# A change to a kernel

A Trainium2 kernel in Tile for eight cores. Each change is traced through the code before it is run; then its result is given, and at the end why.

## The inputs

From the reference program:

~~~python
D_MODEL = 1024
BATCH = 1
SEQ = 2048
DEPTH = 1
N_MEM = 256
MIX_WIDTH = D_MODEL
CONV_WIDTH = MIX_WIDTH // 2
CONV_GROUPS = 8
CONV_K = 3
GLA_HEADS = 4
GLA_DV = (MIX_WIDTH - CONV_WIDTH) // GLA_HEADS
GLA_DK = GLA_DV // 2
GLA_K_TOTAL = GLA_HEADS * GLA_DK
GLA_V_TOTAL = GLA_HEADS * GLA_DV
GLA_LOWRANK = 16
GLA_GATE_NORM = 16.0
GLA_CHUNK = 64
XA_HEADS = 4
XA_HEAD_DIM = D_MODEL // XA_HEADS
D_FF = 4 * D_MODEL
EPS = 1e-6
SPLITS = [CONV_WIDTH, CONV_WIDTH, CONV_WIDTH,
          GLA_K_TOTAL, GLA_K_TOTAL, GLA_V_TOTAL, GLA_V_TOTAL,
          GLA_LOWRANK, GLA_LOWRANK]
W_IN_COLS = int(sum(SPLITS))
kernel_name = "hybrid_conv_gla_memxattn_encoder_block"
_drawn_inputs = setup_float32
def setup_float32(seed: int = 0) -> dict:
    key = jax.random.key(0)
    ks = jax.random.split(key, 24)
    L, D = DEPTH, D_MODEL
    nrm = lambda k, shape, fan_in: jax.random.normal(k, shape, jnp.float32) * (fan_in ** -0.5)
    gain = lambda k, shape: 1.0 + 0.01 * jax.random.normal(k, shape, jnp.float32)
    bias = lambda k, shape: 0.1 * jax.random.normal(k, shape, jnp.float32)
    return {
        "x": jax.random.normal(ks[0], (BATCH, SEQ, D), jnp.float32),
        "mem": jax.random.normal(ks[1], (BATCH, N_MEM, D), jnp.float32),
        "mix_norm": gain(ks[2], (L, D)),
        "w_in": nrm(ks[3], (L, D, W_IN_COLS), D),
        "conv_w": nrm(ks[4], (L, CONV_K, CONV_WIDTH), CONV_K),
        "conv_norm": gain(ks[5], (L, CONV_WIDTH)),
        "w_af": nrm(ks[6], (L, GLA_LOWRANK, GLA_K_TOTAL), GLA_LOWRANK),
        "b_af": bias(ks[7], (L, GLA_K_TOTAL)),
        "w_ab": nrm(ks[8], (L, GLA_LOWRANK, GLA_K_TOTAL), GLA_LOWRANK),
        "b_ab": bias(ks[9], (L, GLA_K_TOTAL)),
        "gla_norm": gain(ks[10], (L, GLA_DV)),
        "w_out": nrm(ks[11], (L, MIX_WIDTH, D), MIX_WIDTH),
        "xa_norm": gain(ks[12], (L, D)),
        "mem_norm": gain(ks[13], (L, D)),
        "w_xq": nrm(ks[14], (L, D, D), D),
        "w_xkv": nrm(ks[15], (L, D, 2 * D), D),
        "w_xo": nrm(ks[16], (L, D, D), D),
        "mlp_norm": gain(ks[17], (L, D)),
        "w_up": nrm(ks[18], (L, D, D_FF), D),
        "w_down": nrm(ks[19], (L, D_FF, D), D_FF),
        "final_norm": gain(ks[20], (D,)),
    }
def setup_float32(seed=0):
    import zlib
    import numpy as np
    out = dict(_drawn_inputs(seed))
    spreads = {}
    factors = {'mix_norm': 4.293,
     'conv_norm': 8.0,
     'b_af': 5.133,
     'b_ab': 4.993,
     'gla_norm': 8.0,
     'xa_norm': 8.0,
     'mem_norm': 8.0,
     'mlp_norm': 7.247,
     'final_norm': 5.925}
    for name, (base, spread) in spreads.items():
        noise = np.random.default_rng([zlib.crc32(name.encode()), seed]).standard_normal(out[name].shape)
        drawn = base * np.exp(spread * noise) if base else spread * noise
        out[name] = __import__('jax').numpy.asarray(drawn.astype(out[name].dtype))
    for name, factor in factors.items():
        out[name] = (out[name] * factor).astype(out[name].dtype)
    return out
def setup_inputs():
    return {k: jnp.asarray(v).astype(jnp.bfloat16) for k, v in setup_float32(0).items()}
~~~

## The kernel

This version passes the check below. Parts that the changes do not touch are left out, as marked.

~~~python
import numpy as np
import concourse.bass as bass
import concourse.tile as tile
from concourse import mybir
from concourse.libnrt import PhysicalAddress, get_dma_mask_from_physical, logical_to_physical_core_id
BF = mybir.dt.bfloat16
F32 = mybir.dt.float32
FH = mybir.dt.float16
AF = mybir.ActivationFunctionType
OP = mybir.AluOpType
AX = mybir.AxisListType
ET = mybir.EngineType
EPS = 1e-6
NENG = 8
GROUPS = [list(range(8))]
def input_shard_spec():
    r = ("core_a", "core_b", "hbm")
    return {
        "x": (None, r, None),
        "w_xkv": (None, None, r),
        "w_xq": (None, r, None),
        "w_xo": (None, None, r),
    }
def bcast(ap, n):
    return ap.unsqueeze(len(ap.shape)).to_broadcast(list(ap.shape) + [n])
def kernel(tc, ins, outs):
    nc = tc.nc
    V, S, G, PE = nc.vector, nc.scalar, nc.gpsimd, nc.tensor
# ... lines 29 to 55 left out
    W = {k: ins[k][0].rearrange("(k p) n -> p k n", p=128)
         for k in ("w_in", "w_out", "w_xkv", "w_xo", "w_up", "w_down")}
    from contextlib import ExitStack
    with ExitStack() as es:
        cst = es.enter_context(tc.tile_pool(name="cst", bufs=1))
        wp = es.enter_context(tc.tile_pool(name="wp", bufs=6))
        big = es.enter_context(tc.tile_pool(name="big", bufs=1))
        wk = es.enter_context(tc.tile_pool(name="wk", bufs=2))
        ps = es.enter_context(tc.tile_pool(name="ps", bufs=8, space=bass.MemoryType.PSUM))
        es.enter_context(tc.manual_schedule(engines={ET.PE, ET.Activation, ET.DVE, ET.Pool, ET.SP}))
        def psum(shape, dt=F32, name="bank"):
            return ps.tile(shape, dt, tag="bank", name=name)
        xt = big.tile([128, 2, 1024], BF, tag="k4", bufs=8, name="xt")
        ck = cst.tile([128, 898], mybir.dt.uint16, name="ck")
        S.preload_act_table_set("natural_log_exp_and_others")
        idh = ck[:, 0:128].bitcast(FH)
        ident, ones, blk1 = (ck[:, i * 128:i * 128 + 128].bitcast(BF) for i in (1, 2, 3))
        maskt = ck[:, 512:640]
        cum = [ck[:, 640 + dd * 128:768 + dd * 128].bitcast(FH) for dd in range(2)]
        halves = ck[:, 896:898].bitcast(FH)
        for b in range(2):
            nc.sync.dma_start(out=xt[:, b, :], in_=x[b * 128:b * 128 + 128, :])
        nc.sync.dma_start(out=ck[:], in_=t_cst[:])
        prow = cst.tile([8, 128], BF, name="prow")
        prow2 = cst.tile([24, 128], BF, name="prow2")
        prow3 = cst.tile([25, 128], BF, name="prow3")
        def rows(ap1d):
            return ap1d.rearrange("(k p) -> k p", p=128)
        S.dma_start(out=prow[0:8, :], in_=rows(ins["mix_norm"][0]))
        wab = cst.tile([33, 512], BF, name="wab")
        V.memset(wab[:], 0.0)
        epst = cst.tile([128, 1], F32, name="epst")
        V.memset(epst[:], EPS)
        lnst = cst.tile([128, 1], F32, name="lnst")
        V.memset(lnst[:], -float(np.log(16.0)))
        S.dma_start(out=wab[0:16, 0:256], in_=ins["w_af"][0])
        S.dma_start(out=wab[16:32, 256:512], in_=ins["w_ab"][0])
        rallf = big.tile([128, 8, 264], F32, tag="k8a", name="rall")
        rall = rallf[:].bitcast(BF)
        kva = big.tile([128, 8, 512], FH, tag="k8b", name="kva")
        wqk = big.tile([128, 8, 1024], BF, tag="k16a", name="wqk")
        vwo = big.tile([128, 8, 8, 128], BF, name="vwo")
        halg = big.tile([128, 8, 16], FH, name="halg")
        ex = ExitStack()
        cc = ex.enter_context(tc.collective(replica_groups=GROUPS, shared_outs=[rallf[:], kva[:], halg[:], wqk[:], vwo[:]], sems=5))
        def share(dst, src, i):
            inc = cc.remote_dma_broadcast_einops(dst, src, remote_sem=cc.sems[i], repeat="R p f -> S p R f")
            cc.wait_inc(cc.sems[i], inc, acquire=[dst])
        off = 0
        G.dma_start(out=wab[32:33, 0:256], in_=ins["b_af"][0:1, :])
        G.dma_start(out=wab[32:33, 256:512], in_=ins["b_ab"][0:1, :])
        pmt = cst.tile([128, 48], F32, name="pmt")
        for nm, n in (("mem_norm", 8), ("conv_w", 12), ("conv_norm", 4), ("gla_norm", 1), ("xa_norm", 8), ("mlp_norm", 8), ("final_norm", 8)):
            src = ins[nm][0] if nm != "final_norm" else ins[nm][:]
            if nm == "conv_w":
                src = src.rearrange("j d -> (j d)")
            G.dma_start(out=prow2[off:off + n, :] if off < 24 else prow3[off - 24:off - 24 + n, :], in_=rows(src))
            off += n
            if nm == "conv_norm":
                G.dma_start(out=pmt[:], in_=t_pm[bass.ds(pid, 1), :, :].rearrange("a p f -> (a p) f"))
        def wchunk(key, k0, k1, c0, c1, eng=nc.sync):
            n = (k1 - k0) * (c1 - c0)
            t = wp.tile([128, n], BF, tag="w", name="w_" + key)
            v = t[:].rearrange("p (k n) -> p k n", k=k1 - k0)
            eng.dma_start(out=v, in_=W[key][:, k0:k1, c0:c1])
            return v
        wlr = cst.tile([128, 8, 32], BF, name="wlr")
        nc.sync.dma_start(out=wlr[:], in_=W["w_in"][:, :, 3072:3104])
        w_qk = wchunk("w_in", 0, 8, 1536, 2048)
        memt = big.tile([128, 2, 1024], BF, tag="k4", bufs=8, name="memt")
        nc.sync.dma_start(out=memt[:], in_=mem.rearrange("(b p) d -> p b d", p=128))
        w_v = wchunk("w_in", 0, 8, 2048, 2560)
        wkv = cst.tile([128, 8, 256], BF, name="wkv")
        wqs = big.tile([128, 1024], BF, name="wqs")
        wos = big.tile([128, 8, 128], BF, name="wos")
        cfk = cst.tile([128, 32], F32, name="cfk")
        V.memset(cfk[:], 1.0)
        V.memset(cfk[:, 0:32:8], 0.0)
        warm = cst.tile([128, 512], BF, name="warm")
        V.memset(warm[:], 0.0)
        pw = psum([128, 512])
        def warm_up(n):
            for i in range(n):
                PE.matmul(pw[:], lhsT=warm[:, 0:128], rhs=warm[:], start=True, stop=True)
        warm_up(9)
        gf = cst.tile([128, 64], F32, name="gf")
        g_mix, g_mem, g_conv, g_gla = gf[:, 0:8], gf[:, 12:20], gf[:, 32:36], gf[:, 36:37]
        g_xa, g_mlp, g_fin = gf[:, 37:45], gf[:, 45:53], gf[:, 53:61]
        def sumsq(xap, n, width, on_act):
            junk = wk.tile([128, 1024], BF, tag="w2k", name="junk", bufs=6)
            ss = wk.tile([128, 1], F32, tag="ss", name="ss", bufs=4)
            if on_act:
                S.activation(junk[:n, :width], xap, AF.Square, accum_out=ss[:n])
            else:
                V.scalar_tensor_tensor(junk[:n, :width], xap, 1.0, xap, OP.mult, OP.mult, accum_out=ss[:n])
            return ss
        def rstd(ss, n, width):
            S.activation(ss[:n], ss[:n], AF.Ln, scale=1.0 / width, bias=epst[:n])
            S.activation(ss[:n], ss[:n], AF.Exp, scale=-0.5)
        def trans_T(xs):
            pa_, pb_ = psum([128, 5, 128], FH), psum([128, 3, 128], FH)
            for k in range(8):
                PE.transpose(pa_[:, k, :] if k < 5 else pb_[:, k - 5, :], xs[:, k * 128:k * 128 + 128], idh)
            return pa_, pb_
        def evac_T(p, dst, g, n=5):
            V.tensor_tensor(dst[:, 0:n, :], p[0][:], bcast(g[:, 0:n], 128), OP.mult)
            for k in range(n, 8):
                S.activation(dst[:, k, :], p[1][:, k - n, :], AF.Copy, scale=g[:, k:k + 1])
        hT = big.tile([128, 8, 258], FH, tag="k4", bufs=8, name="hT")
        ss0 = sumsq(xt[:, 0, :], 128, 1024, True)
        ss1 = sumsq(xt[:, 1, :], 128, 1024, False)
        p_g = psum([128, 8], BF)
        PE.transpose(p_g[:], prow[:], ident[0:8, 0:8])
        p_gm = p_g
        payf = big.tile([128, 264], F32, name="pay")
        lr = big.tile([33, 256], BF, name="lr")
        V.memset(lr[32:33, :], 1.0)
        V.memset(payf[:, 260:264], 0.0)
        warm_up(2)
        rstd(ss0, 128, 1024)
        rstd(ss1, 128, 1024)
        xs_, px = [], []
        for b, ss in ((0, ss0), (1, ss1)):
            xs = wk.tile([128, 128], FH, tag="w1k", name="xs", bufs=8)
            V.tensor_scalar(xs[:], idh, ss[:], None, OP.mult)
            px.append([psum([128, n, 128]) for n in ((4, 4) if b == 0 else (4, 2, 2))])
            for k in range(8):
                PE.matmul(px[b][k // 4][:, k % 4, :] if b == 0 or k < 6 else px[b][2][:, k - 6, :], lhsT=xt[:, b, k * 128:k * 128 + 128],
                          rhs=xs[:], start=True, stop=True)
        warm_up(5)
        V.tensor_copy(gf[:, 0:8], p_gm[:])
        evac_T(px[0], hT[:, :, 1:129], g_mix, 4)
        V.tensor_tensor(hT[:, 0:4, 129:257], px[1][0][:], bcast(g_mix[:, 0:4], 128), OP.mult)
        V.tensor_tensor(hT[:, 4:6, 129:257], px[1][1][:], bcast(g_mix[:, 4:6], 128), OP.mult)
        for k in (6, 7):
            S.activation(hT[:, k, 129:257], px[1][2][:, k - 6, :], AF.Copy, scale=g_mix[:, k:k + 1])
        hal = big.tile([128, 8, 2], FH, name="hal")
        G.tensor_copy(hal[:], hT[:, :, 1:257:255])
        share(halg[:], hal[:].rearrange("p k s -> p (k s)"), 2)
        def proj(p_ap, w, c0, n, rhs, nk=8):
            for k in range(nk):
                PE.matmul(p_ap, lhsT=w[:, k, c0:c0 + n], rhs=rhs(k), start=(k == 0), stop=(k == nk - 1))
        own = lambda k: hT[:, k, 1:257]
        full = lambda k: hT[:, k, :]
        plr = psum([32, 256])
        proj(plr[:], wlr, 0, 32, own)
        S.copy(lr[0:32, :], plr[:])
        S.dma_start(out=wkv[:], in_=W["w_xkv"])
        w_cu = wchunk("w_in", 0, 8, 1024, 1536, S)
# ... lines 205 to 210 left out
        for b in range(2):
            PE.matmul(pz[b][:], lhsT=lr[:, b * 128:b * 128 + 128], rhs=wab[:], start=True, stop=True)
        gw = wp.tile([128, 4, 512], F32, tag="w", name="gw")
        la, mn = gw[:, 0:2, :], gw[:, 2:4, :]
        lah = big.tile([128, 2, 512], FH, tag="u2", name="lah")
        proj(pk[:, 1, :], w_qk, 384, 128, own)
        mss = [None, None]
        V.tensor_scalar(mn[:, 1, :], pz[1][:], 0.0, None, OP.min)
        S.activation(la[:, 0, :], pz[0][:], AF.Abs)
        V.tensor_scalar(mn[:, 0, :], pz[0][:], 0.0, None, OP.min)
        S.activation(la[:, 1, :], pz[1][:], AF.Abs)
        S.activation(la[:, 0, :], la[:, 0, :], AF.Exp, scale=-1.0)
        S.activation(la[:, 1, :], la[:, 1, :], AF.Exp, scale=-1.0)
        mss[0] = sumsq(memt[:, 0, :], 128, 1024, False)
        S.activation(la[:, 0, :], la[:, 0, :], AF.Ln, bias=1.0)
        S.activation(la[:, 1, :], la[:, 1, :], AF.Ln, bias=1.0)
        for b in range(2):
            V.tensor_tensor(lah[:, b, :], mn[:, b, :], la[:, b, :], OP.subtract)
        mss[1] = sumsq(memt[:, 1, :], 128, 1024, False)
        kT = big.tile([128, 2, 256], FH, name="kT")
        qT = big.tile([128, 2, 256], FH, name="qT")
        S.copy(kT[:], pk[:])
        pq = psum([128, 2, 256])
        for t in range(2):
            proj(pq[:, t, :], w_qk, t * 128, 128, own)
        vt = big.tile([128, 2, 512], FH, name="vt")
        pv_ = [psum([128, 512]) for b in range(2)]
        def vproj(b, k0, k1):
            for k in range(k0, k1):
                PE.matmul(pv_[b][:], lhsT=hT[:, k, 1 + b * 128:129 + b * 128], rhs=w_v[:, k, :], start=(k == 0), stop=(k == 7))
# ... lines 241 to 243 left out
        for dd in range(2):
            for t in range(2):
                for b in range(2):
                    fs = slice(dd * 256 + t * 128, dd * 256 + t * 128 + 128)
                    PE.matmul(ppc[dd][:, t * 2 + b, :], lhsT=lah[:, b, fs], rhs=cum[dd], start=True, stop=True)
                    PE.matmul(phs[:, dd * 4 + t * 2 + b, :], lhsT=lah[:, b, fs], rhs=halves, start=True, stop=True)
        ek = big.tile([128, 4, 256], F32, tag="k4", bufs=8, name="ek")
        eq = big.tile([128, 4, 256], F32, tag="k4", bufs=8, name="eq")
        kd = big.tile([128, 4, 256], BF, name="kd")
        qd = big.tile([128, 4, 256], BF, name="qd")
        kd8 = kd[:].rearrange("p i (b t) -> p (i b) t", b=2)
        a12 = cst.tile([128, 8, 2], F32, name="a12")
        a1, a2 = a12[:, :, 0], a12[:, :, 1]
        dcy = cst.tile([128, 8], F32, name="dcy")
        hs_ = cst.tile([128, 8, 2], F32, name="hs_")
        def edir(dst, dd, sign):
            S.activation(dst[:, dd * 2:dd * 2 + 2, :].rearrange("p a b -> p (a b)"), ppc[dd][:].rearrange("p a b -> p (a b)"),
                         AF.Exp, scale=s16 * sign * (1 - 2 * dd))
        for dd in range(2):
            edir(ek, dd, -1)
            V.tensor_tensor(kd[:, dd * 2:dd * 2 + 2, :], kT[:], ek[:, dd * 2:dd * 2 + 2, :], OP.mult)
        S.copy(hs_[:], phs[:])
        S.activation(a12[:], hs_[:], AF.Exp, scale=s16)
        rstd(mss[0], 128, 1024)
        rstd(mss[1], 128, 1024)
        mxs = []
        for b in range(2):
            xs = wk.tile([128, 1024], FH, tag="w2k", name="xs", bufs=6)
            V.tensor_scalar(xs[:], memt[:, b, :], mss[b][:], None, OP.mult)
            mxs.append(xs)
        V.tensor_tensor(dcy[:], a1, a2, OP.mult)
        vproj(0, 4, 8)
        vproj(1, 0, 8)
        kdt = big.tile([128, 8, 128], BF, tag="v2", name="kdt")
        pkt = [psum([128, 4, 128], BF) for dd in range(2)]
        for i in range(8):
            PE.transpose(pkt[i // 4][:, i % 4, :], kd8[:, i, :], ident)
        S.copy(vt[:, 0, :], pv_[0][:])
        S.copy(kdt[:, 4:8, :], pkt[1][:])
        S.copy(vt[:, 1, :], pv_[1][:])
        V.tensor_copy(kdt[:, 0:4, :], pkt[0][:])
        mT = big.tile([128, 8, 256], FH, tag="k4", bufs=8, name="mT")
        p_g = psum([128, 24], BF)
        PE.transpose(p_g[:], prow2[:], ident[0:24, 0:24])
        pm_ = [trans_T(mxs[0])]
        V.tensor_copy(gf[:, 12:36], p_g[:])
        S.activation(qT[:], pq[:], AF.Copy, scale=0.125)
        evac_T(pm_[0], mT[:, :, 0:128], g_mem)
        for dd in range(2):
            edir(eq, dd, 1)
        U = big.tile([128, 8, 128], F32, tag="k4", bufs=8, name="U")
# ... lines 295 to 314 left out
        hsel = big.tile([128, 2, 8, 8], F32, name="hsel")
# ... lines 316 to 324 left out
        G.dma_start(out=wqs[:], in_=ins["w_xq"][0])
        G.dma_start(out=wos[:], in_=W["w_xo"])
        pm_.append(trans_T(mxs[1]))
        evac_T(pm_[1], mT[:, :, 128:256], g_mem)
        yT = big.tile([128, 8, 256], FH, tag="k4", bufs=8, name="yT")
        conv_yc = [None, None]
        def conv_mm(t, fill=()):
            fill = iter(fill)
            def step(n=2):
                for _, f in zip(range(n), fill):
                    f()
            pcu = psum([128, 258])
            proj(pcu[:], w_cu, t * 128, 128, full)
            cu = wk.tile([128, 258], FH, tag="w1k", name="cu", bufs=8)
# ... lines 339 to 341 left out
            hp = wk.tile([128, 258], F32, tag="w1k", name="hp", bufs=8)
            V.tensor_tensor(hp[:], pcc[:], cu[:], OP.mult)
            step()
            acc = wk.tile([128, 256], F32, tag="w1k", name="acc", bufs=8)
# ... lines 346 to 353 left out
            if t % 2 == 0:
                conv_yc[t // 2] = wk.tile([128, 2, 256], F32, tag="w2k", name="yc", bufs=6)
            V.tensor_tensor(conv_yc[t // 2][:, t % 2, :], pcb[:], acc[:], OP.mult)
        csq = [None, None]
        def conv_sq(h):
            yc = conv_yc[h]
            sq = wk.tile([128, 2, 256], BF, tag="w1k", name="sq", bufs=8)
            S.activation(sq[:], yc[:], AF.Square)
            csq[h] = sq
        def conv_norm(h):
            yc, sq = conv_yc[h], csq[h]
            pss = psum([128, 512])
            PE.matmul(pss[:], lhsT=blk1, rhs=sq[:].rearrange("p a b -> p (a b)"), start=True, stop=True)
            l = wk.tile([128, 2, 256], F32, tag="w2k", name="rl", bufs=6)
            lf = l[:].rearrange("p a b -> p (a b)")
            S.activation(lf, pss[:], AF.Ln, scale=1.0 / 64, bias=epst[:])
            S.activation(lf, lf, AF.Exp, scale=-0.5)
            for t2 in range(2):
                t = h * 2 + t2
                V.scalar_tensor_tensor(yT[:, t, :], yc[:, t2, :], g_conv[:, t:t + 1], l[:, t2, :], OP.mult, OP.mult)
        def mem_kv():
            kv = big.tile([128, 512], FH, name="kv")
            pkm = psum([128, 2, 256])
            for t in range(2):
                proj(pkm[:, t, :], wkv, t * 128, 128, lambda k: mT[:, k, :])
            S.copy(kv[:], pkm[:].rearrange("p t m -> p (t m)"))
            share(kva[:], kv[:], 1)
        kT_ = lambda j: kva[:, j // 2, (j % 2) * 256:(j % 2) * 256 + 256]
        vT_ = lambda j, mt: kva[:, 4 + j // 2, (j % 2) * 256 + mt * 128:(j % 2) * 256 + mt * 128 + 128]
        wqT = big.tile([128, 8, 128], BF, name="wqT")
        def wq_T():
            p = psum([128, 8, 128], BF)
            for k in range(8):
                PE.transpose(p[:, k, :], wqs[:, k * 128:k * 128 + 128], ident)
            S.copy(wqT[:], p[:])
        def fold_qk():
            o = big.tile([128, 1024], BF, tag="u2", name="wqko")
            for hp in range(2):
                p = psum([128, 2, 256])
                for e in range(2):
                    for kk in range(2):
                        j = (hp * 2 + e) * 2 + kk
                        PE.matmul(p[:, e, :], lhsT=wqT[:, j, :], rhs=kT_(j), start=(kk == 0), stop=(kk == 1))
                S.copy(o[:, hp * 512:hp * 512 + 512], p[:].rearrange("p a b -> p (a b)"))
            share(wqk[:], o[:], 3)
        pvo = []
        def fold_vo():
            for hp in range(2):
                p = psum([128, 4, 128])
                for i in range(4):
                    h, mt = hp * 2 + i // 2, i % 2
                    for kk in range(2):
                        PE.matmul(p[:, i, :], lhsT=vT_(h * 2 + kk, mt), rhs=wos[:, h * 2 + kk, :], start=(kk == 0), stop=(kk == 1))
                pvo.append(p)
        def share_vo():
            o = big.tile([128, 8, 128], BF, tag="v2", name="vwoo")
            for hp in range(2):
                V.tensor_copy(o[:, hp * 4:hp * 4 + 4, :], pvo[hp][:])
            share(vwo[:].rearrange("p r t n -> p r (t n)"), o[:].rearrange("p t n -> p (t n)"), 4)
        sg = big.tile([128, 4, 256], FH, name="sg")
        def gate(h):
            pg = psum([128, 2, 256])
            for t2 in range(2):
                proj(pg[:, t2, :], w_g, (h * 2 + t2) * 128, 128, own)
            e_ = wk.tile([128, 2, 256], F32, tag="w2k", name="eg", bufs=6)
            S.activation(e_[:], pg[:], AF.Exp, scale=-1.0)
            S.activation(e_[:], e_[:], AF.Ln, bias=1.0)
            S.activation(e_[:], e_[:], AF.Exp, scale=-1.0)
            V.scalar_tensor_tensor(sg[:, h * 2:h * 2 + 2, :], pg[:], g_gla, e_[:], OP.mult, OP.mult)
        po = [None, None]
        def intra(e):
# ... lines 425 to 431 left out
            at = wk.tile([128, 2, 2, 128], FH, tag="w1k", name="at", bufs=8)
# ... lines 433 to 436 left out
        def intra_o(e, ats):
            po[e] = psum([128, 2, 2, 128], name=f"po{e}")
            for b in range(2):
                for t in range(2):
                    h = t * 2 + e
                    first = b == 0 and t == 0
                    PE.matmul(po[e][:, t, b, :], lhsT=vt[:, b, h * 128:h * 128 + 128], rhs=ats[:, b, t, :],
                              start=first, stop=False, skip_group_check=not first)
        Sst = big.tile([128, 4, 128], F32, name="Sst")
        Sb = big.tile([128, 8, 128], BF, name="Sb")
        wgt = cst.tile([128, 32], F32, name="wgt")
        def weights():
            lall = cst.tile([128, 32], F32, name="lall")
            incl = cst.tile([128, 32], F32, name="incl")
# ... lines 451 to 454 left out
            V.tensor_tensor(lall3, ld.rearrange("p j i -> p i j"), pm3, OP.mult)
            V.tensor_tensor_scan(incl[:], cfk[:], lall[:], 0.0, OP.mult, OP.add)
            V.tensor_tensor(lall3[:, 0:2, :], incl3[:, 0:2, 7:8].to_broadcast([128, 2, 8]), incl3[:, 0:2, :], OP.subtract)
            V.tensor_tensor(lall3[:, 2:4, :], incl3[:, 2:4, :], lall3[:, 2:4, :], OP.subtract)
            S.activation(wgt[:], lall[:], AF.Exp, scale=s16)
            V.tensor_tensor(wgt[:], wgt[:], pmt[:, 0:32], OP.mult)
        def diags(i):
            def one(n, j):
                (V if i < 2 else G).tensor_scalar(dgw[:, i * 7 + n, :], idh, wgt[:, i * 8 + j:i * 8 + j + 1], None, OP.mult)
            return [lambda n=n, j=j: one(n, j) for n, j in enumerate(range(0, 7) if i < 2 else range(1, 8))]
        pS = []
        def combine():
            for dd in range(2):
                p = psum([128, 2, 128])
                pS.append(p)
                for t in range(2):
                    i = dd * 2 + t
                    for n, j in enumerate(range(0, 7) if i < 2 else range(1, 8)):
                        PE.matmul(p[:, t, :], lhsT=dgw[:, i * 7 + n, :], rhs=rall[:, j, i * 128:i * 128 + 128],
                                  start=(n == 0), stop=(n == 6))
        def states(dd):
            ssc = a1 if dd == 0 else a2
            for t in range(2):
                i = dd * 2 + t
                n0 = i * 2 if dd == 0 else i * 2 + 1
                V.scalar_tensor_tensor(Sst[:, i, :], pS[dd][:, t, :], dcy[:, n0:n0 + 1], U[:, n0, :], OP.mult, OP.add)
            for t in range(2):
                i = dd * 2 + t
                n0, n1 = (i * 2, i * 2 + 1) if dd == 0 else (i * 2 + 1, i * 2)
                S.activation(Sb[:, n0, :], pS[dd][:, t, :], AF.Copy, scale=ssc[:, n0:n0 + 1])
                V.tensor_scalar(Sb[:, n1, :], Sst[:, i, :], ssc[:, n1:n1 + 1], None, OP.mult)
        def inter(e):
            sl = slice(e * 64, e * 64 + 64)
            for b in range(2):
                for t in range(2):
                    for dd in range(2):
                        PE.matmul(po[e][:, t, b, :], lhsT=Sb[sl, dd * 4 + t * 2 + b, :],
                                  rhs=qd[sl, dd * 2 + t, b * 128:b * 128 + 128], start=False, stop=(dd == 1),
                                  skip_group_check=not (b == 0 and t == 0))
        def gla_sq(e):
            sq = wk.tile([128, 512], BF, tag="w1k", name="sq", bufs=8)
            S.activation(sq[:], po[e][:].rearrange("p t b c -> p (t b c)"), AF.Square)
            return sq
        def gla_out(e, sq):
            pof = po[e][:].rearrange("p t b c -> p (t b c)")
            pss = psum([128, 512])
            PE.matmul(pss[:], lhsT=ones, rhs=sq[:], start=True, stop=True)
            l = wk.tile([128, 512], F32, tag="w2k", name="rl", bufs=6)
            S.activation(l[:], pss[:], AF.Ln, scale=1.0 / 128, bias=epst[:])
            S.activation(l[:], l[:], AF.Exp, scale=-0.5)
            on = wk.tile([128, 2, 256], FH, tag="w1k", name="on", bufs=8)
            V.tensor_tensor(on[:].rearrange("p a b -> p (a b)"), pof, l[:], OP.mult)
            V.tensor_tensor(yT[:, 4 + e:8:2, :], on[:], sg[:, e:4:2, :], OP.mult)
# ... lines 508 to 511 left out
        dgt = big.tile([128, 28, 128], FH, tag="k16b", name="dgt")
        dgw = dgt[:]
        w_o.append(wchunk("w_out", 4, 8, 0, 1024))
        w_up = [wchunk("w_up", 0, 8, 512 * i, 512 * i + 512) for i in range(6)]
        conv_mm(1)
# ... lines 517 to 522 left out
        p_g = psum([128, 26], BF)
        PE.transpose(p_g[:, 0:25], prow3[:], ident[0:25, 0:25])
        V.tensor_copy(gf[:, 36:61], p_g[:, 0:25])
        conv_norm(0)
# ... lines 527 to 532 left out
        conv_norm(1)
        combine()
        fold_vo()
        states(0)
        states(1)
        share_vo()
        gate(1)
        intra_o(0, at0)
        intra_o(1, at1)
        x1 = big.tile([128, 8, 256], F32, tag="k16b", name="x1")
        h2 = big.tile([128, 8, 256], BF, tag="k4", bufs=8, name="h2")
        sq1 = big.tile([128, 8, 256], BF, tag="k4", bufs=8, name="sq1")
        pwo = {}
        def wout_part(b, h, ks, first=False, last=False):
            bs = slice(b * 128, b * 128 + 128)
            if first:
                pwo[b, h] = psum([128, 4, 128], name=f"pwo{b}{h}")
            p = pwo[b, h]
            for m in range(4):
                mm = h * 4 + m
                if first:
                    PE.matmul(p[:, m, :], lhsT=xt[:, b, mm * 128:mm * 128 + 128], rhs=ident, start=(m == 0), stop=False,
                              skip_group_check=m > 0)
                for k in ks:
                    PE.matmul(p[:, m, :], lhsT=w_o[k // 4][:, k % 4, mm * 128:mm * 128 + 128], rhs=yT[:, k, bs],
                              start=False, stop=last and k == ks[-1], skip_group_check=m > 0)
        inter(0)
        sq_a = gla_sq(0)
        inter(1)
        sq_b = gla_sq(1)
        wout_part(0, 0, range(4), first=True)
        gla_out(0, sq_a)
        wout_part(0, 1, range(4), first=True)
        gla_out(1, sq_b)
        wout_part(1, 0, range(4), first=True)
        wout_part(1, 1, range(4), first=True)
        for b in range(2):
            for h in range(2):
                wout_part(b, h, (4, 6))
        for b in range(2):
            bs = slice(b * 128, b * 128 + 128)
            for h in range(2):
                wout_part(b, h, (5, 7), last=True)
                p = pwo[b, h]
                hs = slice(h * 4, h * 4 + 4)
                V.tensor_tensor(h2[:, hs, bs], p[:], bcast(g_xa[:, hs], 128), OP.mult)
                S.activation(sq1[:, hs, bs], p[:], AF.Square)
                S.copy(x1[:, hs, bs], p[:])
        x2 = [big.tile([128, 4, 256], F32, tag="k4", bufs=8, name=f"x2{h}") for h in range(2)]
        h3 = big.tile([128, 8, 256], BF, tag="k4", bufs=8, name="h3")
        sq2 = big.tile([128, 8, 256], BF, tag="k4", bufs=8, name="sq2")
        rq, pr, mx, sm, psc, ppt, prT = {}, {}, {}, {}, {}, {}, {}
        half = lambda b: slice(b * 128, b * 128 + 128)
        def stat(b):
            pst = psum([128, 2])
            for k in range(8):
                PE.matmul(pst[:, 0:1], lhsT=sq1[:, k, half(b)], rhs=ones[:, 0:1], start=(k == 0), stop=(k == 7))
            rq[b] = wk.tile([128, 2], F32, tag="rq", name="rq")
            S.activation(rq[b][:, 1:2], pst[:, 0:1], AF.Ln, scale=1.0 / 1024, bias=epst[:])
            S.activation(rq[b][:, 0:1], rq[b][:, 1:2], AF.Exp, scale=-0.5, bias=lnst[:])
            V.tensor_scalar(rq[b][:, 1:2], rq[b][:, 0:1], -1.0, None, OP.mult)
        def scores(b, h2_, k0=0, k1=8):
            if h2_ == 0 and k0 == 0:
                pr[b] = wk.tile([128, 4, 256], BF, tag="w2k", name="pr", bufs=6)
                mx[b] = wk.tile([128, 4], F32, tag="mx", name="mx")
                sm[b] = wk.tile([128, 4], F32, tag="sm", name="sm")
            if k0 == 0:
                psc[b, h2_] = psum([128, 2, 256])
            p = psc[b, h2_][:].rearrange("p a b -> p (a b)")
            for k in range(k0, k1):
                PE.matmul(p, lhsT=h2[:, k, half(b)], rhs=wqk[:, k, h2_ * 512:h2_ * 512 + 512], start=(k == 0), stop=(k == 7))
        def softmax(b, h2_):
            p = psc[b, h2_]
            hs = slice(h2_ * 2, h2_ * 2 + 2)
            V.tensor_reduce(mx[b][:, hs], p[:], AX.X, OP.max)
            V.tensor_scalar(mx[b][:, hs], mx[b][:, hs], rq[b][:, 1:2], None, OP.mult)
            for e in range(2):
                h = h2_ * 2 + e
                S.activation(pr[b][:, h, :], p[:, e, :], AF.Exp, bias=mx[b][:, h:h + 1], scale=rq[b][:, 0:1], accum_out=sm[b][:, h:h + 1])
        def softnorm(b):
            V.reciprocal(sm[b][:], sm[b][:])
            for h in range(4):
                V.tensor_scalar(pr[b][:, h, :], pr[b][:, h, :], sm[b][:, h:h + 1], None, OP.mult)
        def pT(b):
            ppt = [psum([128, 4, 128], BF) for i in range(2)]
            prT[b] = wk.tile([128, 8, 128], BF, tag="w2k", name="prT", bufs=6)
            for h in range(4):
                for mt in range(2):
                    PE.transpose(ppt[h // 2][:, (h % 2) * 2 + mt, :], pr[b][:, h, mt * 128:mt * 128 + 128], ident)
            for i in range(2):
                V.tensor_copy(prT[b][:, i * 4:i * 4 + 4, :], ppt[i][:])
        pxo = {}
        def xo(b, h, m0=0, m1=4):
            if m0 == 0:
                pxo[b, h] = psum([128, 4, 128], name="pxo")
            p = pxo[b, h]
            for m in range(m0, m1):
                for k in range(8):
                    PE.matmul(p[:, m, :], lhsT=vwo[:, h * 4 + m, k, :], rhs=prT[b][:, k, :], start=(k == 0), stop=(k == 7))
        def xo_add(b, h):
            hs, bs = slice(h * 4, h * 4 + 4), half(b)
            V.tensor_tensor(x2[h][:, :, bs], pxo[b, h][:], x1[:, hs, bs], OP.add)
        def xo_out(b, h):
            hs, bs = slice(h * 4, h * 4 + 4), half(b)
            V.tensor_tensor(h3[:, hs, bs], x2[h][:, :, bs], bcast(g_mlp[:, hs], 128), OP.mult)
            S.activation(sq2[:, hs, bs], x2[h][:, :, bs], AF.Square)
        actt = [big.tile([128, 16, 256], BF, tag="k8" + "ab"[i], name=f"act{i}") for i in range(2)]
        def relu2(p, dst):
            ru = wk.tile([128, 512], BF, tag="w1k", name="ru", bufs=8)
            S.activation(ru[:], p[:].rearrange("p a b -> p (a b)"), AF.Relu)
            r3 = ru[:].rearrange("p (a b) -> p a b", a=p.shape[1])
            V.tensor_tensor(dst, r3, r3, OP.mult)
        upp = {}
        def up_half(c, b, m0, m1):
            if m0 == 0:
                upp[c, b] = psum([128, 4, 128], name="upp")
            p = upp[c, b]
            for m in range(m0, m1):
                proj(p[:, m, :], w_up[c], m * 128, 128, lambda k: h3[:, k, half(b)])
            if m1 == 4:
                relu2(p, actt[0][:, c * 4:c * 4 + 4, half(b)])
        scores(0, 0)
        stat(0)
# ... lines 656 to 683 left out
        wd67 = big.tile([128, 8, 1024], BF, tag="vwo", name="wd67")
        for i in range(2):
            nc.sync.dma_start(out=wd67[:, i * 4:i * 4 + 4, :], in_=W["w_down"][:, 24 + i * 4:28 + i * 4, :])
        w_d5 = [big.tile([128, 2, 1024], BF, tag="k4", bufs=8, name=f"wd5{i}") for i in range(4)]
        for i in range(4):
            nc.sync.dma_start(out=w_d5[i][:], in_=W["w_down"][:, 16 + i * 2:18 + i * 2, :])
        w_up += [wchunk("w_up", 0, 8, 512 * i, 512 * i + 512) for i in range(6, 8)]
        for i in range(4):
            t = wchunk("w_down", 4 * i, 4 * i + 4, 0, 1024)
            w_dn += [t[:, k, :] for k in range(4)]
        w_dn += [w_d5[k // 2][:, k % 2, :] for k in range(8)] + [wd67[:, k, :] for k in range(8)]
        up_half(1, 0, 0, 4)
        up_half(0, 1, 0, 4)
        up_half(1, 1, 0, 4)
        for c in range(2, 8):
            for mp in range(2):
                p = psum([128, 2, 256])
                for m in range(2):
                    proj(p[:, m, :], w_up[c], (mp * 2 + m) * 128, 128, lambda k: h3[:, k, :])
                j = c * 4 + mp * 2
                relu2(p, actt[j // 16][:, j % 16:j % 16 + 2, :])
            if c == 2:
                pst = psum([128, 256])
                for k in range(8):
                    PE.matmul(pst[:], lhsT=ones, rhs=sq2[:, k, :], start=(k == 0), stop=(k == 7))
                r2b = big.tile([128, 256], F32, name="r2b")
                V.tensor_scalar(r2b[:], pst[:], 1.0 / 1024, EPS, OP.mult, OP.add)
                V.reciprocal(r2b[:], r2b[:])
        ex.close()
        gat = [big.tile([128, 8, 1024], BF, tag="k16" + "ab"[b], name=f"gat{b}") for b in range(2)]
        ov = out[0].rearrange("(r b p) d -> b p r d", r=8, b=2)
        cc = es.enter_context(tc.collective(replica_groups=GROUPS, shared_outs=[gat[0][:], gat[1][:]], sems=5))
        def gather(b, rows, parts):
            for arm in tc.SwitchCoreId([ET.Pool, ET.SP], n=512):
                me = arm.logical % 8
                dst = logical_to_physical_core_id(arm.logical % 128 - me, arm.node_id_4, trn_type="TRN2")
                pa = PhysicalAddress.from_phys(dst)
                if me == 0 and b == 0:
                    cc.wait_entry_barrier(synchronizes=[gat[0][:], gat[1][:]])
                free = get_dma_mask_from_physical(arm.pa.phys, dst)
                eng = [e for e in range(16) if free >> e & 1][:NENG]
                for c0, c1, sem in parts:
                    if me:
                        cc.remote_dma(gat[b][rows, me, c0:c1], gat[b][rows, 0, c0:c1], remote_sem=cc.sems[sem], pid=pa.pnc,
                                      routing_id=pa.rid, dma_engine_mask=sum(1 << e for e in eng))
                    else:
                        cc.wait_inc(cc.sems[sem], 7 * NENG, acquire=[gat[b][rows, 1:8, c0:c1]])
                        nc.sync.dma_start(out=ov[b][rows, :, c0:c1], in_=gat[b][rows, :, c0:c1])
        class Group:
            def __init__(self, t0, n, b, r0):
                self.n, self.b, self.tok, self.rows = n, b, slice(t0, t0 + n), slice(r0, r0 + n)
                self.yg = wk.tile([128, 8, 128], BF, tag="w2k", name="yg", bufs=6)
                self.sq = wk.tile([128, 8, 128], BF, tag="w2k", name="ysq", bufs=6)
                self.pt, self.pst = None, None
            def product(self, m0, m1):
                n, tok = self.n, self.tok
                p = psum([128, m1 - m0, n])
                for m in range(m0, m1):
                    for k in range(32):
                        PE.matmul(p[:, m - m0, :], lhsT=w_dn[k][:, m * 128:m * 128 + 128],
                                  rhs=actt[k // 16][:, k % 16, tok], start=(k == 0), stop=(k == 31))
                yt = wk.tile([128, 4, 128], F32, tag="w2k", name="y", bufs=6)
                y = yt[:, 0:m1 - m0, 0:n]
                V.tensor_tensor(y, p[:], r2b[:, tok].unsqueeze(1).to_broadcast([128, m1 - m0, n]), OP.mult)
                V.tensor_tensor(y, y, x2[m0 // 4][:, m0 % 4:m0 % 4 + m1 - m0, tok], OP.add)
                S.activation(self.sq[:, m0:m1, 0:n], y, AF.Square)
                V.tensor_tensor(self.yg[:, m0:m1, 0:n], y, bcast(g_fin[:, m0:m1], n), OP.mult)
            def turn(self, m0, m1):
                if m0 == 0:
                    self.pt = [psum([128, 4, 128], BF) for i in range(2)]
                    self.pst = psum([128, 2])
                for m in range(m0, m1):
                    PE.transpose(self.pt[m // 4][self.rows, m % 4, :], self.yg[:, m, 0:self.n], ident)
                for m in range(m0, m1):
                    PE.matmul(self.pst[self.rows, 0:1], lhsT=self.sq[:, m, 0:self.n], rhs=ones[:, 0:1], start=(m == 0), stop=(m == 7))
            def store(self, parts):
                r, b = self.rows, self.b
                rf = wk.tile([128, 1], F32, tag="rf", name="rf")
                S.activation(rf[r], self.pst[r, 0:1], AF.Ln, scale=1.0 / 1024, bias=epst[r])
                S.activation(rf[r], rf[r], AF.Exp, scale=-0.5)
                S.activation(gat[b][r, 0, 0:512], self.pt[0][r].rearrange("p a b -> p (a b)"), AF.Copy, scale=rf[r])
                V.tensor_scalar(gat[b][r, 0, 512:1024], self.pt[1][r].rearrange("p a b -> p (a b)"), rf[r], None, OP.mult)
                gather(b, r, parts)
        ga, gb, gc = Group(0, 128, 0, 0), Group(128, 64, 1, 0), Group(192, 64, 1, 64)
        ga.product(0, 4)
        ga.product(4, 8)
        gb.product(0, 4)
        ga.turn(0, 8)
        ga.store([(0, 1024, 0)])
        gb.product(4, 8)
        gc.product(0, 4)
        gb.turn(0, 8)
        gb.store([(0, 1024, 1)])
        gc.product(4, 7)
        gc.turn(0, 4)
        gc.product(7, 8)
        gc.turn(4, 7)
        gc.turn(7, 8)
        gc.store([(0, 512, 2), (512, 1024, 3)])
~~~

## The check

Each version is built for the chip and then run in the instruction-level simulator with its race detector on. The run must end, and the outputs must be finite and agree with the reference within bounds. A version can fail by a data race, a semaphore race, a deadlock, NaN or inf, wrong values, a read of memory that it has not written, or a refusal by the build. The simulator fills memory that was never written with NaN and refuses most reads of bytes that still belong to an earlier tile. Tile gives a tile its slot at its first write; tiles of one tag take their slots in the order in which the code first writes them, while other ready work may be reordered; a deadlock over slots is found when the kernel is built. The race detector takes semaphore waits and drains, with what follows from them, as order. Queue order serves between TensorE's matmuls and transposes, except in the row-tile case below; on another engine it does not order a compute instruction's write after an earlier compute instruction's read, whatever the distance. It also counts as data races, when nothing orders them, two engines on one PSUM bank and 32-partition quadrant, reads included; two matmuls from different row tiles of one tiling mode into one bank and quadrant; and two Pool instructions in which different Q7 cores both read or both write the same 16 partitions, the cores being counted from each operand's start partition. A wait on an engine's compute instruction covers its earlier compute instructions. Most reads of SBUF or PSUM bytes last written under another tensor's name are refused, padding included.

## Change 1, to the kernel above

~~~diff
--- before.py
+++ after.py
@@ -168,12 +168,16 @@
         PE.transpose(p_g[:], prow[:], ident[0:8, 0:8])
         p_gm = p_g
         payf = big.tile([128, 264], F32, name="pay")
-        lr = big.tile([33, 256], BF, name="lr")
+        lr = big.tile([33, 256], BF, tag="lr", name="lr")
         V.memset(lr[32:33, :], 1.0)
         V.memset(payf[:, 260:264], 0.0)
-        warm_up(2)
         rstd(ss0, 128, 1024)
         rstd(ss1, 128, 1024)
+        pxr = []
+        for b in range(2):
+            pxr.append(psum([128, 8, 128], BF))
+            for k in range(8):
+                PE.transpose(pxr[b][:, k, :], xt[:, b, k * 128:k * 128 + 128], ident)
         xs_, px = [], []
         for b, ss in ((0, ss0), (1, ss1)):
             xs = wk.tile([128, 128], FH, tag="w1k", name="xs", bufs=8)
@@ -189,6 +193,9 @@
         V.tensor_tensor(hT[:, 4:6, 129:257], px[1][1][:], bcast(g_mix[:, 4:6], 128), OP.mult)
         for k in (6, 7):
             S.activation(hT[:, k, 129:257], px[1][2][:, k - 6, :], AF.Copy, scale=g_mix[:, k:k + 1])
+        xT = big.tile([128, 8, 256], BF, tag="xT", name="xT")
+        for b in range(2):
+            V.tensor_copy(xT[:, :, b * 128:b * 128 + 128], pxr[b][:])
         hal = big.tile([128, 8, 2], FH, name="hal")
         G.tensor_copy(hal[:], hT[:, :, 1:257:255])
         share(halg[:], hal[:].rearrange("p k s -> p (k s)"), 2)
@@ -539,7 +546,8 @@
         gate(1)
         intra_o(0, at0)
         intra_o(1, at1)
-        x1 = big.tile([128, 8, 256], F32, tag="k16b", name="x1")
+        x1f = big.tile([128, 16, 256], F32, tag="k16b", name="x1f")
+        x1, sqf = x1f[:, 0:8, :], x1f[:, 8:14, :]
         h2 = big.tile([128, 8, 256], BF, tag="k4", bufs=8, name="h2")
         sq1 = big.tile([128, 8, 256], BF, tag="k4", bufs=8, name="sq1")
         pwo = {}
@@ -550,12 +558,9 @@
             p = pwo[b, h]
             for m in range(4):
                 mm = h * 4 + m
-                if first:
-                    PE.matmul(p[:, m, :], lhsT=xt[:, b, mm * 128:mm * 128 + 128], rhs=ident, start=(m == 0), stop=False,
-                              skip_group_check=m > 0)
                 for k in ks:
                     PE.matmul(p[:, m, :], lhsT=w_o[k // 4][:, k % 4, mm * 128:mm * 128 + 128], rhs=yT[:, k, bs],
-                              start=False, stop=last and k == ks[-1], skip_group_check=m > 0)
+                              start=first and m == 0 and k == ks[0], stop=last and k == ks[-1], skip_group_check=m > 0)
         inter(0)
         sq_a = gla_sq(0)
         inter(1)
@@ -575,9 +580,9 @@
                 wout_part(b, h, (5, 7), last=True)
                 p = pwo[b, h]
                 hs = slice(h * 4, h * 4 + 4)
-                V.tensor_tensor(h2[:, hs, bs], p[:], bcast(g_xa[:, hs], 128), OP.mult)
-                S.activation(sq1[:, hs, bs], p[:], AF.Square)
-                S.copy(x1[:, hs, bs], p[:])
+                V.tensor_tensor(x1[:, hs, bs], p[:], xT[:, hs, bs], OP.add)
+                V.tensor_tensor(h2[:, hs, bs], x1[:, hs, bs], bcast(g_xa[:, hs], 128), OP.mult)
+                S.activation(sq1[:, hs, bs], x1[:, hs, bs], AF.Square)
         x2 = [big.tile([128, 4, 256], F32, tag="k4", bufs=8, name=f"x2{h}") for h in range(2)]
         h3 = big.tile([128, 8, 256], BF, tag="k4", bufs=8, name="h3")
         sq2 = big.tile([128, 8, 256], BF, tag="k4", bufs=8, name="sq2")
@@ -636,7 +641,9 @@
             hs, bs = slice(h * 4, h * 4 + 4), half(b)
             V.tensor_tensor(h3[:, hs, bs], x2[h][:, :, bs], bcast(g_mlp[:, hs], 128), OP.mult)
             S.activation(sq2[:, hs, bs], x2[h][:, :, bs], AF.Square)
-        actt = [big.tile([128, 16, 256], BF, tag="k8" + "ab"[i], name=f"act{i}") for i in range(2)]
+        actt = [big.tile([128, 16 - i * 4, 256], BF, tag="k8" + "ab"[i], name=f"act{i}") for i in range(2)]
+        actt.append(big.tile([128, 4, 256], BF, tag="v2", name="act2"))
+        act = lambda k: (actt[0], k) if k < 16 else (actt[1], k - 16) if k < 28 else (actt[2], k - 28)
         def relu2(p, dst):
             ru = wk.tile([128, 512], BF, tag="w1k", name="ru", bufs=8)
             S.activation(ru[:], p[:].rearrange("p a b -> p (a b)"), AF.Relu)
@@ -695,24 +702,32 @@
         up_half(1, 0, 0, 4)
         up_half(0, 1, 0, 4)
         up_half(1, 1, 0, 4)
+        def sqsum():
+            t = big.tile([128, 256], BF, tag="lr", name="sqs")
+            G.tensor_tensor(sqf[:, 0:4, :], sq2[:, 0:4, :], sq2[:, 4:8, :], OP.add)
+            G.tensor_tensor(sqf[:, 4:6, :], sqf[:, 0:2, :], sqf[:, 2:4, :], OP.add)
+            G.tensor_tensor(t[:], sqf[:, 4, :], sqf[:, 5, :], OP.add)
+            return t[:]
         for c in range(2, 8):
             for mp in range(2):
                 p = psum([128, 2, 256])
                 for m in range(2):
                     proj(p[:, m, :], w_up[c], (mp * 2 + m) * 128, 128, lambda k: h3[:, k, :])
                 j = c * 4 + mp * 2
-                relu2(p, actt[j // 16][:, j % 16:j % 16 + 2, :])
+                t, j = act(j)
+                relu2(p, t[:, j:j + 2, :])
             if c == 2:
+                sqs = sqsum()
+            if c == 5:
                 pst = psum([128, 256])
-                for k in range(8):
-                    PE.matmul(pst[:], lhsT=ones, rhs=sq2[:, k, :], start=(k == 0), stop=(k == 7))
+                PE.matmul(pst[:], lhsT=ones, rhs=sqs, start=True, stop=True)
                 r2b = big.tile([128, 256], F32, name="r2b")
                 V.tensor_scalar(r2b[:], pst[:], 1.0 / 1024, EPS, OP.mult, OP.add)
                 V.reciprocal(r2b[:], r2b[:])
         ex.close()
         gat = [big.tile([128, 8, 1024], BF, tag="k16" + "ab"[b], name=f"gat{b}") for b in range(2)]
         ov = out[0].rearrange("(r b p) d -> b p r d", r=8, b=2)
-        cc = es.enter_context(tc.collective(replica_groups=GROUPS, shared_outs=[gat[0][:], gat[1][:]], sems=5))
+        cc = es.enter_context(tc.collective(replica_groups=GROUPS, shared_outs=[gat[0][:], gat[1][:]], sems=6))
         def gather(b, rows, parts):
             for arm in tc.SwitchCoreId([ET.Pool, ET.SP], n=512):
                 me = arm.logical % 8
@@ -734,14 +749,14 @@
                 self.n, self.b, self.tok, self.rows = n, b, slice(t0, t0 + n), slice(r0, r0 + n)
                 self.yg = wk.tile([128, 8, 128], BF, tag="w2k", name="yg", bufs=6)
                 self.sq = wk.tile([128, 8, 128], BF, tag="w2k", name="ysq", bufs=6)
-                self.pt, self.pst = None, None
+                self.pt, self.pst, self.npt = None, None, 4 if t0 == 192 else 2
             def product(self, m0, m1):
                 n, tok = self.n, self.tok
                 p = psum([128, m1 - m0, n])
                 for m in range(m0, m1):
                     for k in range(32):
                         PE.matmul(p[:, m - m0, :], lhsT=w_dn[k][:, m * 128:m * 128 + 128],
-                                  rhs=actt[k // 16][:, k % 16, tok], start=(k == 0), stop=(k == 31))
+                                  rhs=act(k)[0][:, act(k)[1], tok], start=(k == 0), stop=(k == 31))
                 yt = wk.tile([128, 4, 128], F32, tag="w2k", name="y", bufs=6)
                 y = yt[:, 0:m1 - m0, 0:n]
                 V.tensor_tensor(y, p[:], r2b[:, tok].unsqueeze(1).to_broadcast([128, m1 - m0, n]), OP.mult)
@@ -750,10 +765,11 @@
                 V.tensor_tensor(self.yg[:, m0:m1, 0:n], y, bcast(g_fin[:, m0:m1], n), OP.mult)
             def turn(self, m0, m1):
                 if m0 == 0:
-                    self.pt = [psum([128, 4, 128], BF) for i in range(2)]
+                    self.pt = [psum([128, 8 // self.npt, 128], BF) for i in range(self.npt)]
                     self.pst = psum([128, 2])
                 for m in range(m0, m1):
-                    PE.transpose(self.pt[m // 4][self.rows, m % 4, :], self.yg[:, m, 0:self.n], ident)
+                    q = 8 // self.npt
+                    PE.transpose(self.pt[m // q][self.rows, m % q, :], self.yg[:, m, 0:self.n], ident)
                 for m in range(m0, m1):
                     PE.matmul(self.pst[self.rows, 0:1], lhsT=self.sq[:, m, 0:self.n], rhs=ones[:, 0:1], start=(m == 0), stop=(m == 7))
             def store(self, parts):
@@ -761,8 +777,13 @@
                 rf = wk.tile([128, 1], F32, tag="rf", name="rf")
                 S.activation(rf[r], self.pst[r, 0:1], AF.Ln, scale=1.0 / 1024, bias=epst[r])
                 S.activation(rf[r], rf[r], AF.Exp, scale=-0.5)
-                S.activation(gat[b][r, 0, 0:512], self.pt[0][r].rearrange("p a b -> p (a b)"), AF.Copy, scale=rf[r])
-                V.tensor_scalar(gat[b][r, 0, 512:1024], self.pt[1][r].rearrange("p a b -> p (a b)"), rf[r], None, OP.mult)
+                w = 1024 // self.npt
+                for i in range(self.npt):
+                    o, p = gat[b][r, 0, i * w:i * w + w], self.pt[i][r].rearrange("p a b -> p (a b)")
+                    if i % 2:
+                        S.activation(o, p, AF.Copy, scale=rf[r])
+                    else:
+                        V.tensor_scalar(o, p, rf[r], None, OP.mult)
                 gather(b, r, parts)
         ga, gb, gc = Group(0, 128, 0, 0), Group(128, 64, 1, 0), Group(192, 64, 1, 64)
         ga.product(0, 4)
@@ -779,4 +800,4 @@
         gc.product(7, 8)
         gc.turn(4, 7)
         gc.turn(7, 8)
-        gc.store([(0, 512, 2), (512, 1024, 3)])
+        gc.store([(i * 256, i * 256 + 256, 2 + i) for i in range(4)])
~~~

### Trace

1. Hunks in order.
 - `lr` gets an explicit tag "lr"; `warm_up(2)` goes; two PSUM tiles `pxr[b]` [128,8,128] BF take 16 transposes of `xt`.
 - `xT` [128,8,256] BF in `big` is filled from `pxr`.
 - `x1` becomes planes 0:8 of `x1f` (tag k16b), and `sqf` planes 8:14.
 - `wout_part` loses the identity matmul and moves its start flag.
 - The residual add moves to V; `h2` and `sq1` read `x1`.
 - `actt` becomes 16+12+4 planes, the last in tag v2; `act(k)` indexes them.
 - `sqsum()` on Pool; `pst` moves to c == 5 with one matmul.
 - `sems=6`; `npt` banks per group; the store alternates V and S; `gc` sends four parts.

2. PSUM at the start. `pxr[b]` is 8*128*2 = 2048 bytes, one bank. First writes run: pw, p_g, pxr0, pxr1, px0 (two banks), px1a, px1b, px1c. That is nine tiles against `bufs=8`. Does the ninth deadlock? `pw` is written again by `warm_up(5)`, which follows px1c on PE, so it cannot free the slot. `p_g` can: its only reader is `V.tensor_copy(gf[:, 0:8], p_gm[:])`. Ahead of that on V stand ss1, the memsets and the two `xs` products. These need `rstd` on S and `idh`, and none needs px1c. PE therefore waits for the V copy and goes on; no cycle.

3. The tenth tile, `plr`, needs another slot. `evac_T(px[0], ...)` frees px0 (V for k 0..3, S for 4..7), the px1 evacuations follow, and the `xT` copies free pxr0 and pxr1. None of these readers waits on `plr`. `pw` is also done after `warm_up(5)`, as far as printed. The chain advances.

4. `PE.transpose(pxr[b][:, k, :], xt[...], ident)`: BF in, BF out, with `ident` from `ck` loaded by DMA. The Trainium skill's PSUM page says a 2-byte transpose writes pairs of slots as words and overwrites; 128 elements at unit step from a 4-byte boundary land in place. V reads the bank after all eight writes. `xT[f, k, tok]` is x transposed, the same values the removed `lhsT=xt, rhs=ident` matmul added. Both halves of `xT` are written under that name before any read.

5. Space: `xT` adds 4096 bytes, so the printed tiles are summed per partition, padded to 32.
 - `big`: k4 8*4128 = 33024; k8a 8448; k8b 8192; k16a, vwo and k16b 49152; wqs, wos 4096; pay 1056; lr 512; hal 32; halg 256; u2 2048; kT, qT 2048; vt 2048; kd, qd 4096; v2 2048; hsel 512; kv 1024; wqT 2048; sg 2048; Sst 2048; Sb 2048; r2b 1024; xT 4096. Sum 131904.
 - `wp`: 6*8192 = 49152. `wk`: 6*2048 + 8*1056 + 384 = 21120. `cst`: about 10432.
 - Total 212608 against about 208 KiB. It fits by a few hundred bytes at most, provided the unseen lines hold no further untagged tile of size. `sqs` takes the slot of `lr` (512 bytes in both shapes), and k16b was already 16384 for `gat`, so neither adds. This remains a residual risk.

6. `wout_part`: the start flag is `first and m == 0 and k == ks[0]`. For (0,0), m=0, k=0 clears the bank's bits and writes columns 0..127. At m=1, k=0, start is False, the bits of columns 128..255 are clear, so it overwrites; k=1..3 add. The later calls (4,6) and (5,7) pass first=False and add. The skill's PSUM page gives this idiom: first_mm only on the first matmul of the bank, with disjoint columns. Stop falls at k=7. Sums come out right.

7. `V.tensor_tensor(x1[...], p[:], xT[...], OP.add)` has one PSUM input and one SBUF input, which is legal. `h2` and `sq1` then read `x1` from SBUF, so only V reads the bank after PE. Tile records the V-to-V and V-to-S dependencies. `xt` is free earlier than before, which only eases k4.

8. `x1f` follows `dgt` in k16b; `combine` reads `dgt` before x1's first write. `gat1` then needs `x1f` released: its readers are `xo_add` and the three Pool adds, all issued before the second collective is entered, and none depends on it. Planes 14:16 are never read.

9. `act(k)`: j runs 8..30 in steps of 2. j=14 gives actt[0] 14:16; j=16 gives actt[1] 0:2; j=26 gives actt[1] 10:12; j=28 gives actt[2] 0:2; j=30 gives 2:4. No pair crosses 16 or 28. `product` maps k=31 to actt[2] plane 3. All 32 planes are written on all 256 tokens; planes 0..7 come from `up_half` for both halves.

10. v2 slot: kdt, then `vwoo`, then `act2`, 2048 bytes each. `vwoo` is the source of the broadcast in `share_vo`. Could V write `act2` at c=7 while that send still reads? `cc.wait_inc` with `acquire=[dst]` covers arrivals, not the local source. The slot itself is held by the tile's release, which depends on every accessor, the send among them, and Tile emits the wait. This is the first send source in the printed code whose slot is reused, so the closing rests on the send being recorded with its completion rather than its issue.

11. `sqsum`: inputs BF SBUF, `sqf` F32, all starting at partition 0, so each Q7 core keeps its own 16 partitions. Planes 0:4 are written before the second add reads 0:2 and 2:4; planes 4 and 5 before the third. Tile orders them. `sq2` is complete here, since the old code summed all eight planes at this same point. `lr`, the earlier tenant, was last read by the `pz` matmuls. `sqs` rounds each sum of eight squares to BF once, about 2^-9 relative, averaged by the matmul over 128 partitions: too small to matter. No accumulator output is involved.

12. `pst` at c == 5: one matmul with start and stop, read by V, then `r2b`, before the first `product`. `sqs` depends on the Squares on S before the c loop and on the Pool adds at c == 2. Ordered.

13. Tail. `ga` and `gb`: npt=2, q=4, w=512, the old geometry with V and S swapped. `gc`: npt=4, q=2, w=256; m=0..7 land in pt[0]..pt[3]. First writes: pt0, pt1, pst, the product(7,8) bank, pt2, pt3; six live at most for `gc`, and earlier groups' banks are released by their stores. V and S read different banks, after all of `gc`'s PE writes to them.

14. Semaphores: `gc` uses 2+i = 2..5, within `sems=6`; ga has 0, gb 1. Each sem has one part and one wait of 7*8 = 56 from seven peers. Part i covers columns i*256..i*256+256, exactly the piece written by evacuation i. No wait can be met by another part's increments.

15. Weighing: no printed line gives a certain fault. The riskiest new access is the write of `act2` over the `vwoo` send source, closed by the release that depends on all accessors; next is the narrow SBUF margin. The forecast is that the version passes. Should it fail, a race at v2 or a space refusal would be the likely form.

Verdict before the run: it passes the check (chance of passing: 77 in 100).

### Result

The version passed the check.

## Why change 1 passed

A near version deadlocked:

~~~text
concourse.bass_interp.DeadlockException: Deadlock detected!
Tile sqs0_1568 (needed by I-1571, InstTensorTensor from kernel.py::707) is waiting for a slot of tag 'k4' of pool 'big' (bufs=8); all of that tag's slots are held by h3_1092, sq2_1093, wd50_1400, wd51_1401, wd52_1402, wd53_1403, x20_1090, x21_1091.
If the tiles on a line above must be live at the same time, raise bufs= for their tag or give some of them another tag.
Core 0, ins I-1572, InstTensorTensor from kernel.py::708 deadlocked waiting for instruction I-1571, InstTensorTensor from kernel.py::707 to complete in instruction I-1572
[cut]
~~~

From that version to this one:

~~~diff
--- before.py
+++ after.py
@@ -547,5 +547,6 @@
         intra_o(0, at0)
         intra_o(1, at1)
-        x1 = big.tile([128, 8, 256], F32, tag="k16b", name="x1")
+        x1f = big.tile([128, 16, 256], F32, tag="k16b", name="x1f")
+        x1, sqf = x1f[:, 0:8, :], x1f[:, 8:14, :]
         h2 = big.tile([128, 8, 256], BF, tag="k4", bufs=8, name="h2")
         sq1 = big.tile([128, 8, 256], BF, tag="k4", bufs=8, name="sq1")
@@ -703,10 +704,9 @@
         up_half(1, 1, 0, 4)
         def sqsum():
-            t = [big.tile([128, 4, 256], F32, tag="k4", bufs=8, name="sqs0"), big.tile([128, 2, 256], F32, tag="u2", name="sqs1"),
-                 big.tile([128, 256], BF, tag="lr", name="sqs2")]
-            G.tensor_tensor(t[0][:], sq2[:, 0:4, :], sq2[:, 4:8, :], OP.add)
-            G.tensor_tensor(t[1][:], t[0][:, 0:2, :], t[0][:, 2:4, :], OP.add)
-            G.tensor_tensor(t[2][:], t[1][:, 0, :], t[1][:, 1, :], OP.add)
-            return t[2][:]
+            t = big.tile([128, 256], BF, tag="lr", name="sqs")
+            G.tensor_tensor(sqf[:, 0:4, :], sq2[:, 0:4, :], sq2[:, 4:8, :], OP.add)
+            G.tensor_tensor(sqf[:, 4:6, :], sqf[:, 0:2, :], sqf[:, 2:4, :], OP.add)
+            G.tensor_tensor(t[:], sqf[:, 4, :], sqf[:, 5, :], OP.add)
+            return t[:]
         for c in range(2, 8):
             for mp in range(2):
~~~

The place where it could most easily have broken is where the Pool sums of `sq2` keep their partial results. In the near version `sqs0` was a ninth tile of tag k4 with `bufs=8`. The message lists the eight holders: h3, sq2, x20, x21 and wd50 to wd53.

None of them can leave before `sqs0` is written. `sq2` is read by that very add, `h3` by the up projections for c = 3 to 7, `x2` by `product`, and the four `w_d5` tiles by `product` for k = 16 to 23. On PE the up projections for c = 6 and 7 and every `product` stand behind the `pst` matmul of c == 5, which reads the sums; `product` also reads `r2b`, which comes from them. So the first `G.tensor_tensor` waited for a slot whose release lay behind it.

In this version the line `x1, sqf = x1f[:, 0:8, :], x1f[:, 8:14, :]` puts the partials in planes 8 to 13 of a k16b tile that is already held for `x1`. Only `sqs` needs a slot, that of tag "lr", and `lr` was last read by the `pz` matmuls long before. `gat1`, the next k16b tile, is written only after the sums.

The deciding rule comes from the message and the check: tiles of one tag share `bufs` slots, and a cycle over them is found at the build.

On a chip. No chip run of this version is shown, and a pass in the simulator leaves that open.

The trace in hindsight. Steps 8 and 11 decided it: `sqf` lives inside `x1f`, and `sqs` takes the place of `lr`. Neither step counted the k4 tiles live at that point, which is where the near version broke, though both name the storage that avoids it.

Step 10 holds on the printed lines in "This is the first send source in the printed code whose slot is reused": `wqko` takes tag u2 after `lah` but has no later tenant in this version, and neither have `hal` and `kv`, so `vwoo` is the only printed send source with one.

Step 8 is false in its list of the readers of `x1f`: the `h2` product on V and the Square on S read it too, and the first of the three Pool adds only writes it. All of these come before the second collective, so its conclusion stands. Step 5 rested on left-out lines, and the pass settles its space doubt; the pass also settles step 10's doubt in the simulator only.

To carry over. When a change adds a scratch tile, count the live tiles of its tag at its first write and check whether any holder's release waits on that write; planes of a tile already held need no slot.
